# A change to a kernel

A Trainium2 kernel in Tile. Each change is traced through the code before it is run; then its result is given, and at the end why.

## The inputs

From the reference program:

~~~python
D_MODEL = 2048
BATCH = 1
SEQ = 256
DEPTH = 1
MEM_LEN = 256
D_MIX = D_MODEL
POOL_WIDTH = D_MIX // 4
POOL_WINDOWS = (2, 4, 8, 16)
POOL_GROUPS = len(POOL_WINDOWS)
POOL_GROUP_DIM = POOL_WIDTH // POOL_GROUPS
MLA_V_DIM = 128
MLA_HEADS = (D_MIX // 2) // MLA_V_DIM
MLA_NOPE_DIM = 128
MLA_ROPE_DIM = 64
MLA_QK_DIM = MLA_NOPE_DIM + MLA_ROPE_DIM
Q_LORA_RANK = 512
KV_LORA_RANK = 256
X_HEADS = 4
X_WIDTH = D_MIX // 4
X_HEAD_DIM = X_WIDTH // X_HEADS
D_FF = 5632
CONV_WIDTH = 3
ROPE_THETA = 10000.0
NORM_EPS = 1e-6
Q_BLOCK = 128
IN_COLS = POOL_WIDTH + Q_LORA_RANK + KV_LORA_RANK + MLA_ROPE_DIM + X_WIDTH
IN_SPLITS = (
    POOL_WIDTH,
    POOL_WIDTH + Q_LORA_RANK,
    POOL_WIDTH + Q_LORA_RANK + KV_LORA_RANK,
    POOL_WIDTH + Q_LORA_RANK + KV_LORA_RANK + MLA_ROPE_DIM,
)
kernel_name = "hybrid_pool_mla_memxattn_convglu"
_drawn_inputs = setup_inputs
def setup_inputs(seed: int = 0) -> dict:
    key = jax.random.key(seed)
    ks = jax.random.split(key, 24)
    f32 = jnp.float32
    L = DEPTH
    def nrm(k, shape, scale):
        return jax.random.normal(k, shape, f32) * scale
    def gain(k, n):
        return 1.0 + 0.02 * jax.random.normal(k, (L, n), f32)
    return {
        "x": nrm(ks[0], (BATCH, SEQ, D_MODEL), 1.0),
        "mem": nrm(ks[1], (BATCH, MEM_LEN, D_MODEL), 1.0),
        "g_mix": gain(ks[2], D_MODEL),
        "w_in": nrm(ks[3], (L, D_MODEL, IN_COLS), D_MODEL ** -0.5),
        "g_q_lat": gain(ks[4], Q_LORA_RANK),
        "w_q_up": nrm(ks[5], (L, Q_LORA_RANK, MLA_HEADS * MLA_QK_DIM), Q_LORA_RANK ** -0.5),
        "g_kv_lat": gain(ks[6], KV_LORA_RANK),
        "w_kv_up": nrm(ks[7], (L, KV_LORA_RANK, MLA_HEADS * (MLA_NOPE_DIM + MLA_V_DIM)), KV_LORA_RANK ** -0.5),
        "g_q_mla": gain(ks[8], MLA_QK_DIM),
        "g_k_mla": gain(ks[9], MLA_QK_DIM),
        "w_pool": nrm(ks[10], (L, POOL_GROUPS, POOL_GROUP_DIM, POOL_GROUP_DIM), POOL_GROUP_DIM ** -0.5),
        "pool_scale": 1.0 + 0.1 * jax.random.normal(ks[11], (L, POOL_WIDTH), f32),
        "g_mem": gain(ks[12], D_MODEL),
        "w_mem_kv": nrm(ks[13], (L, D_MODEL, 2 * X_WIDTH), D_MODEL ** -0.5),
        "g_q_x": gain(ks[14], X_HEAD_DIM),
        "g_k_x": gain(ks[15], X_HEAD_DIM),
        "w_o": nrm(ks[16], (L, D_MIX, D_MODEL), D_MIX ** -0.5),
        "g_ffn": gain(ks[17], D_MODEL),
        "w_gate": nrm(ks[18], (L, D_MODEL, D_FF), D_MODEL ** -0.5),
        "w_up": nrm(ks[19], (L, D_MODEL, D_FF), D_MODEL ** -0.5),
        "conv_w": nrm(ks[20], (L, CONV_WIDTH, D_FF), CONV_WIDTH ** -0.5),
        "conv_b": nrm(ks[21], (L, D_FF), 0.01),
        "w_down": nrm(ks[22], (L, D_FF, D_MODEL), D_FF ** -0.5),
    }
def setup_inputs(seed=0):
    import zlib
    import numpy as np
    out = dict(_drawn_inputs(seed))
    spreads = {}
    factors = {'g_mix': 5.477,
     'g_q_lat': 8.0,
     'g_kv_lat': 8.0,
     'g_q_mla': 8.0,
     'g_k_mla': 8.0,
     'g_mem': 8.0,
     'g_q_x': 8.0,
     'g_k_x': 8.0,
     'g_ffn': 4.067,
     'conv_b': 26.708}
    for name, (base, spread) in spreads.items():
        noise = np.random.default_rng([zlib.crc32(name.encode()), seed]).standard_normal(out[name].shape)
        drawn = base * np.exp(spread * noise) if base else spread * noise
        out[name] = __import__('jax').numpy.asarray(drawn.astype(out[name].dtype))
    for name, factor in factors.items():
        out[name] = (out[name] * factor).astype(out[name].dtype)
    return out
~~~

## The kernel

This version passes the check below. Parts that the changes do not touch are left out, as marked.

~~~python
import math
from contextlib import ExitStack
import numpy as np
import concourse.bass as bass
import concourse.tile as tile
from concourse import mybir
from concourse._compat import with_exitstack
from concourse.masks import make_causal_mask, make_identity
F32 = mybir.dt.float32
F32R = mybir.dt.float32r
BF16 = mybir.dt.bfloat16
AF = mybir.ActivationFunctionType
ALU = mybir.AluOpType
AX = mybir.AxisListType
P = 128
T = 256
NT = 2
D = 2048
KD = D // P
H = 8
NOPE = 128
ROPE = 64
QK = NOPE + ROPE
QR = 512
KVR = 256
XH = 4
XD = 128
DFF = 5632
KF = DFF // P
M = 256
EPS = 1e-6
WINDOWS = (2, 4, 8, 16)
STG = 2048
HS = 1024
NN = 512
PAIRS = KF // 2
KIND = "pSSSsSSSSSsSSSSSSSSSpp"
ORDER = (0, 1, 15, 2, 3, 16, 4, 5, 21, 17, 6, 7, 18, 8, 9, 19, 10, 11, 20, 12, 13, 14)
AWAY = (15, 16, 17, 18, 19, 20)
SEVEN = tuple(j for j, k in zip(ORDER, KIND) if k != "p")
SUMMED = tuple((c, j) for c in range(2) for j, k in zip(ORDER, KIND) if k == "S")
VEC = [
    ("g_mix", KD), ("g_ffn", KD), ("g_q_lat", QR // P), ("g_kv_lat", KVR // P),
    ("gq_nope", 1), ("gk_nope", 1), ("g_q_x", 1), ("g_k_x", 1), ("pool_scale", 4),
    ("cw0", KF), ("cw1", KF), ("cw2", KF), ("conv_b", KF),
]
VOFF = {}
_o = 0
for _n, _w in VEC:
    VOFF[_n] = _o
    _o += _w
NVEC = _o
TAB = {"cos": (0, NT * 32), "sin": (64, NT * 32), "gq": (128, 64), "gk": (192, 64), "edge": (256, 64)}
NTAB = 320
@with_exitstack
def layer(ctx, tc, xT_d, xn_d, memT_d, vec_d, tab_d, w_z_d, w_mqkr_d, w_q_d, w_kv_d, w_mem_d, w_pool_d, w_o_d,
          w_g_d, w_u_d, w_dn_d, out_d):
    nc = tc.nc
    const = ctx.enter_context(tc.tile_pool(name="const", bufs=1))
    stage = ctx.enter_context(tc.tile_pool(name="stage", bufs=1))
    psm = ctx.enter_context(tc.tile_pool(name="psm", bufs=4, space=bass.MemoryType.PSUM))
    psa = ctx.enter_context(tc.tile_pool(name="psa", bufs=4, space=bass.MemoryType.PSUM))
    uid = [0]
    def nm(s):
        uid[0] += 1
        return f"{s}_{uid[0]}"
    def ps_main():
        return psm.tile([P, 512], F32, tag="m", name=nm("psm"))
    def ps_aux():
        return psa.tile([P, 512], F32, tag="a", name=nm("psa"))
    def load_w(src, n, cut=STG, kept=False):
        raw = stage.tile([P, STG], F32, tag="wr", name=nm("wr"), bufs=3)
        for c in range(0, n, cut):
            keep(nc.sync.dma_start(raw[:, c:min(n, c + cut)], src[:, c:min(n, c + cut)]), kept)
        return raw[:]
    def keep(ins, on=True):
        return tc.keep_in_program_order(ins) if on else ins
    def split_w(raw, o, n, cut=HS, kept=False, shift=0):
        hi = stage.tile([P, HS + 64], F32R, tag="wh", name=nm("wh"), bufs=4)[:, shift:shift + HS]
        lo = stage.tile([P, HS + 64], F32R, tag="wl", name=nm("wl"), bufs=4)[:, shift:shift + HS]
        for c in range(0, n, cut):
            e = min(n, c + cut)
            keep(nc.scalar.copy(hi[:, c:e], raw[:, o + c:o + e]), kept)
            keep(nc.vector.tensor_tensor(lo[:, c:e], raw[:, o + c:o + e], hi[:, c:e].bitcast(F32), op=ALU.subtract),
                 kept)
        return hi, lo
    def two(act, k):
        if callable(act):
            return act(k)[:, 0], act(k)[:, 1]
        return act[:, k, 0:T], act[:, k, T:2 * T]
    def rounds(act, k, low):
        m = act(k)
        h, l = (m[:, 0], m[:, 1]) if len(m.shape) == 3 else (m[:, 0:T], m[:, T:2 * T])
        return (h,) if low else (h, l)
    def gemm_t(ps, raw, o, act, ks, first=True, last=True, between=None):
        ks = list(ks)
        nk = HS // P
        cs = range(0, len(ks), nk)
        for c in cs:
            kc = ks[c:c + nk]
            parts = split_w(raw, o + c * P, len(kc) * P, shift=16 if c // nk % 2 else 48)
            lows = (False, True) if c // nk % 2 == 0 else (True, False)
            for low in lows:
                for i, k in enumerate(kc):
                    for a, m in enumerate(rounds(act, k, low)):
                        nc.tensor.matmul(ps, parts[low][:, i * P:(i + 1) * P], m,
                                         start=first and c + i + a == 0 and not low,
                                         stop=last and c == cs[-1] and i == len(kc) - 1 and low == lows[1],
                                         skip_group_check=True)
            if between is not None and c == 0:
                between()
    def gemm_z(ps, raw, act, between, low_first):
        nk = HS // P
        parts = [split_w(raw, c * HS, HS, shift=16 if c else 48) for c in range(KD // nk)]
        for low in ((True, False) if low_first else (False, True)):
            for k in range(KD):
                i = k % nk
                for a, m in enumerate(rounds(act, k, low)):
                    keep(nc.tensor.matmul(ps, parts[k // nk][low][:, i * P:(i + 1) * P], m,
                                          start=k + a == 0 and low == low_first,
                                          stop=k == KD - 1 and low != low_first, skip_group_check=True))
            if low == low_first:
                between()
    def gemm_pair(pss, raws, act, between=None):
        nk = HS // P
        for s, (ps, raw) in enumerate(zip(pss, raws)):
# ... lines 127 to 129 left out
            for low in ((False, True) if s == 0 else (True, False)):
                for k in range(KD):
                    i = k % nk
                    for a, m in enumerate(rounds(act, k, low)):
                        nc.tensor.matmul(ps, parts[k // nk][low][:, i * P:(i + 1) * P], m,
                                         start=k + a == 0 and low == (s == 1), stop=k == KD - 1 and low == (s == 0),
                                         skip_group_check=True)
    def gemm_n(pss, hi, lo, act, k0, first, last, kept=False, by_span=False):
        nk, n = hi.shape[1], hi.shape[2]
        nj = len(pss[0])
# ... lines 140 to 143 left out
        for i in range(nk):
            for tt, j in order:
# ... lines 146 to 149 left out
                keep(nc.tensor.matmul(ps, xh, lo[:, i, o], start=False, stop=last and i == nk - 1), kept)
    def split_act(dst, src, scale=None, kept=False):
        h, l = (dst[:, 0], dst[:, 1]) if len(dst.shape) == 3 else (dst[:, 0:T], dst[:, T:2 * T])
        if scale is None:
            nc.scalar.copy(h, src)
            nc.vector.tensor_tensor(l, src, h.bitcast(F32), op=ALU.subtract)
        else:
            keep(nc.scalar.activation(h, src, AF.Copy, scale=scale), kept)
            keep(nc.vector.scalar_tensor_tensor(l, src, scale, h.bitcast(F32), op0=ALU.mult, op1=ALU.subtract), kept)
    vec = const.tile([P, NVEC + KD], F32, name="vec")[:, :NVEC]
    def v(name, i=0):
        o = VOFF[name] + i
        return vec[:, o:o + 1]
    eps = const.tile([P, 1], F32, name="eps")
    nc.vector.memset(eps[:], EPS)
    def rsqrt_(dst, src, scale):
        nc.scalar.activation(dst, src, AF.Sqrt, bias=eps[:], scale=scale)
        nc.vector.reciprocal(dst, dst)
    big = ctx.enter_context(tc.tile_pool(name="big", bufs=1))
    mix = ExitStack()
    mp = mix.enter_context(tc.tile_pool(name="mix", bufs=1))
    identf = mp.tile([P, P], F32, name="identf")
    identb = mp.tile([P, P], BF16, name="identb")
    cmask = mp.tile([P, P], BF16, name="cmask")
    ones = mp.tile([P, P], F32, name="ones")
    nc.vector.memset(ones[:], 1.0)
    x0 = mp.tile([P, 64 + KD * T], F32, tag="x", name="x0")
    xT = x0[:, 64:].rearrange("p (k t) -> p k t", t=T)
    small = mp.tile([P, 192], F32, name="small")
    so = [0]
    def sm(n):
        o = so[0]
        so[0] += n
        return small[:, o:o + n]
    def tok():
        return mp.tile([P, 512], F32, tag="tok", name=nm("tok"), bufs=3)
    def s4():
        return mp.tile([P, 4, T], F32, tag="s4", name=nm("s4"), bufs=2)
    class SumSq:
        def __init__(self):
            self.acc = mp.tile([P, 2, T], F32, tag="ssacc", name=nm("ssacc"), bufs=1)
            self.first = True
        def add(self, ch):
            sq = s4()
            keep(nc.scalar.activation(sq[:], ch, AF.Square))
            if self.first:
                keep(nc.vector.tensor_tensor(self.acc[:], sq[:, 0:2, :], sq[:, 2:4, :], op=ALU.add))
            else:
                for h in (0, 2):
                    keep(nc.vector.tensor_tensor(self.acc[:], self.acc[:], sq[:, h:h + 2, :], op=ALU.add))
            self.first = False
        def done(self):
            nc.vector.tensor_tensor(self.acc[:, 0, :], self.acc[:, 0, :], self.acc[:, 1, :], op=ALU.add)
            return self.acc[:, 0, :]
    def col_sums(ps, src):
        for tt in range(NT):
            nc.tensor.matmul(ps[:, tt:tt + 1], src[:, tt * P:(tt + 1) * P], ones[:, 0:1], start=True, stop=True)
    def head_sq(dst, src):
        sq = mp.tile([P, 512], F32, tag="hsq", name=nm("hsq"), bufs=2)
        s3 = sq[:, :src.shape[1] * src.shape[2]].rearrange("p (h d) -> p h d", h=src.shape[1])
        nc.scalar.activation(s3, src, AF.Square)
        nc.vector.tensor_reduce(dst, s3, axis=AX.X, op=ALU.add)
    def to_features(dst, src, tt, n, scale=None, eng=None, bank=ps_aux):
        ps = bank()
        for i in range(n):
            nc.tensor.transpose(ps[:, i * P:(i + 1) * P], src[:, i * P:(i + 1) * P], identf[:])
        d = dst[:, :, tt * P:(tt + 1) * P]
        p3 = ps[:, :n * P].rearrange("p (i t) -> p i t", t=P)
        if scale is not None:
            nc.scalar.activation(d, p3, AF.Copy, scale=scale)
        elif eng == "v":
            nc.vector.tensor_copy(d, p3)
        else:
            nc.scalar.copy(d, p3)
    KB = 12
    mgs = [big.tile([P, 2, n, T], F32R, tag=t, name="mg") for n, t in ((KB, "act"), (KD - KB, "act2"))]
    def mg(k):
        return mgs[k // KB][:, :, k % KB, :]
    xgs = [mp.tile([P, n, 2 * T], F32R, tag=t, name="xg") for n, t in ((KB, "cat"), (KD - KB, "xgt"))]
    def xg(k):
        return xgs[k // KB][:, k % KB, :]
    def xg2(k):
        return xg(k).rearrange("p (a t) -> p a t", a=2)
    raw0 = stage.tile([P, STG], F32, tag="wr", name=nm("wr"), bufs=3)[:]
# ... lines 234 to 241 left out
    warm = const.tile([P, 1], F32, name="warm")
    nc.scalar.activation(warm[:], eps[:], AF.Sqrt)
    ps = ps_aux()
    for _ in range(10):
        nc.tensor.matmul(ps[:, 0:P], ones[:], ones[:], start=True, stop=True)
    def mem_parts(a, b):
        for j in range(a, b):
            o = 64 - KD + j
            split_act(mg(j), xT[:, j, :], x0[:, o:o + 1], True)
    mv = mp.tile([P, NT, XH, XD], F32, name="mv")
    mqT = mp.tile([P, XH, T], F32, name="mqT")
    mkT = mp.tile([P, XH, M], F32, name="mkT")
    fmk, rm = sm(NT * XH), sm(2)
    ms = SumSq()
    def x_parts(a, b):
        for j in range(a, b):
            split_act(xg(j), xT[:, j, :], v("g_mix", j), True)
# ... lines 259 to 263 left out
        raw = raw0 if c == 0 else load_w(w_mem_d[c], STG, HS if c == 1 else STG)
# ... lines 265 to 280 left out
    ps = ps_aux()
    col_sums(ps, ms.done())
    rsqrt_(rm, ps[:, 0:2], 1.0 / D)
    def mem_key(tt):
        t = tok()
        t3 = t[:].rearrange("p (h d) -> p h d", d=XD)
        f = fmk[:, tt * XH:(tt + 1) * XH]
        nc.scalar.activation(t[:], pss_m[tt][0], AF.Copy, scale=rm[:, tt:tt + 1])
        head_sq(f, t3)
        rsqrt_(f, f, 1.0 / XD)
        nc.vector.tensor_tensor(t3, t3, f.unsqueeze(2).to_broadcast([P, XH, XD]), op=ALU.mult)
        to_features(mkT, t, tt, XH, None, "v", ps_main)
    def mem_val(tt):
        nc.scalar.activation(mv[:, tt], pss_m[tt][1].rearrange("p (h d) -> p h d", d=XD), AF.Copy,
                             scale=rm[:, tt:tt + 1])
    pss_m = pss
    tab = mp.tile([P, NTAB], F32, name="tab")
# ... lines 298 to 301 left out
    rot = mp.tile([P, 2, NT, 4, 32], F32, name="rot")
# ... lines 303 to 313 left out
    def x_load():
        i = len(x_pieces)
        sq = s4()[:].rearrange("p a t -> p (a t)")
        nc.gpsimd.dma_start(sq, xn_d[i // 2][:, (i % 2) * HS:(i % 2 + 1) * HS])
        x_pieces.append(sq)
    def x_square(i):
        sq = x_pieces[i]
        keep(nc.scalar.activation(sq, sq, AF.Square, accum_out=ssq_x[:, i:i + 1]))
    def x_rstd():
        keep(nc.vector.tensor_reduce(rx, ssq_x.rearrange("p (t h) -> p t h", h=2), axis=AX.X, op=ALU.add))
        rsqrt_(rx, rx, 1.0 / D)
        nc.vector.tensor_tensor(rx2, rx, rx, op=ALU.mult)
    NH = 288
    kr = mp.tile([P, NT, ROPE], F32, name="kr")
# ... lines 328 to 331 left out
        raw = load_w(w_mqkr_d[c], 2 * 576)
# ... lines 333 to 346 left out
    rxb = mp.tile([P, T], F32, name="rxb")
    def mq_done():
        x_rstd()
        for tt in range(NT):
            t = tok()
            nc.scalar.copy(t[:, 0:NH], pss[tt][0][:, :NH])
            nc.scalar.copy(t[:, NH:512], pss[tt][1][:, :512 - NH])
            nc.scalar.copy(kr[:, tt, :], pss[tt][1][:, 512 - NH:NH])
            head_sq(fmq3[:, tt], t[:].rearrange("p (h d) -> p h d", d=XD))
            nc.vector.tensor_scalar(fmq3[:, tt], fmq3[:, tt], rx2[:, tt:tt + 1], None, op0=ALU.mult)
# ... lines 357 to 362 left out
        for tt in range(NT):
            nc.vector.tensor_scalar(dx[:, tt * P:(tt + 1) * P], identf[:], rx[:, tt:tt + 1], None, op0=ALU.mult)
        ps = ps_aux()
        nc.tensor.matmul(ps[:, 0:T], ones[:], dx[:, 0:T], start=True, stop=True)
        nc.scalar.copy(rxb[:], ps[:, 0:T])
    class Head:
        def __init__(self, scores, spans, f, v_of, dst):
            self.scores, self.spans, self.f, self.v_of, self.dst = scores, spans, f, v_of, dst
            self.blocks = [(k, i) for k in range(2) for i, (a, b) in enumerate(spans) if b - a > k * P]
        def score(self):
            ps = ps_aux()
            self.scores(ps)
            p = self.p = mp.tile([P, 512], F32, tag="p", name=nm("p"), bufs=2)
            st = mp.tile([P, 8], F32, tag="st", name=nm("st"), bufs=4)
            n = len(self.spans)
            for i, (a, b) in enumerate(self.spans):
                nc.vector.tensor_reduce(st[:, i:i + 1], ps[:, a:b], axis=AX.X, op=ALU.max, negate=True)
            nc.vector.tensor_tensor(st[:, 2:2 + n], st[:, 0:n], self.f, op=ALU.mult)
            for i, (a, b) in enumerate(self.spans):
# ... lines 382 to 386 left out
        def turn(self):
            tp = ps_aux()
            for x, (k, i) in enumerate(self.blocks):
                a = self.spans[i][0]
                keep(nc.tensor.transpose(tp[:, x * P:(x + 1) * P], self.p[:, a + k * P:a + (k + 1) * P], identf[:]))
            self.pT = mp.tile([P, 512], F32, tag="pT", name=nm("pT"), bufs=2)
            nb = len(self.blocks) * P
            nc.scalar.copy(self.pT[:, :nb], tp[:, :nb])
        def values(self):
            nb = len(self.blocks) * P
            o = ps_aux()
            keep(nc.tensor.matmul(o[:, 0:T], self.v_of(0), self.pT[:, 0:T], start=True, stop=False,
                                  skip_group_check=True))
            keep(nc.tensor.matmul(o[:, 2 * T - nb:T] if nb < 2 * T else o[:, 0:T], self.v_of(1), self.pT[:, T:nb],
                                  start=False, stop=True, skip_group_check=True))
            split_act(self.dst, o[:, 0:T])
    def mem_head(h):
        def scores(ps):
            for tt in range(NT):
                keep(nc.tensor.matmul(ps[:, tt * M:(tt + 1) * M], mqT[:, h, tt * P:(tt + 1) * P], mkT[:, h, :],
                                      start=True, stop=True))
        return Head(scores, ((0, M), (M, 2 * M)), fmq3[:, :, h], lambda k: mv[:, k, h, :], catm[:, h, :])
    catm = mp.tile([P, XH, 2 * T], F32R, name="catm")
    mem_heads = [mem_head(h) for h in range(XH)]
    beside = {1: ((0, 0), (1, 0)), 2: ((0, 1),), 3: ((0, 2), (2, 0), (1, 1)), 4: ((1, 2), (3, 0), (2, 1)),
              5: ((2, 2), (3, 1)), 6: ((3, 2),)}
    def mem_steps(m):
        if m == 0:
            mq_done()
        for h, step in beside.get(m, ()):
            (mem_heads[h].score, mem_heads[h].turn, mem_heads[h].values)[step]()
        if m == 6:
            latent_scales()
    dp = ctx.enter_context(tc.tile_pool(name="dram", bufs=1, space=bass.MemoryType.DRAM))
    tsum = dp.tile([P, len(SUMMED), STG], F32, name="tsum")
    def job_place():
        return fp.tile([P, STG], F32, tag="wj", name=nm("wj"), bufs=2)[:]
    def job_load(i, raw):
        keep(nc.gpsimd.dma_start(raw, w_dn_d[SUMMED[i]]))
        return i, raw
    def job_sums(i, raw):
        r = raw.rearrange("p (b n) -> p b n", n=NN)
        for d, a, b in ((1, 0, 1), (0, 2, 0), (2, 2, 1), (3, 3, 2)):
            keep(nc.vector.tensor_tensor(r[:, d], r[:, a], r[:, b], op=ALU.subtract))
        for h in range(2):
            keep(nc.gpsimd.dma_start(tsum[:, i, h * HS:(h + 1) * HS], raw[:, h * HS:(h + 1) * HS]))
    MID = 4
    wa = big.tile([P, 3, STG], F32, tag="act", name="wa")
    wb = big.tile([P, STG], F32, tag="act2", name="wb")
    mid = []
    def mid_jobs(m):
        if m in (2, 3):
            for i in (2 * m - 4, 2 * m - 3):
                mid.append(job_load(i, wa[:, i, :] if i < 3 else wb[:]))
        if m > 2:
            job_sums(*mid.pop(0))
    zl = mp.tile([P, 6, 2 * T], F32R, tag="zl", name="zl")
    zs = mp.tile([P, 2, T], F32, name="zs")
    x1n = mp.tile([P, 64 + NT * D], F32, tag="x", name="x1n")[:, 64:].rearrange("p (t d) -> p t d", d=D)
    for m in range(6):
        raw = load_w(w_z_d[m], STG)
        if m in (1, 3):
            keep(nc.sync.dma_start(x1n[:, m // 2, :], xn_d[m // 2]))
        ps = ps_main()[:, 0:T]
        gemm_z(ps, raw, xg, lambda: mem_steps(m), m % 2 == 1)
        a = zs[:, m // 4, :]
        if m % 4 == 0:
            nc.scalar.activation(a, ps, AF.Square)
        else:
            t = mp.tile([P, T], F32, tag="zsq", name=nm("zsq"), bufs=2)
            nc.scalar.activation(t[:], ps, AF.Square)
            nc.vector.tensor_tensor(a, a, t[:], op=ALU.add)
        split_act(zl[:, m, :], ps, v("g_q_lat", m) if m < 4 else v("g_kv_lat", m - 4))
        mid_jobs(m)
    sl, sl2 = sm(4), sm(4)
    def latent_scales():
        ps = ps_aux()
        for i in range(2):
            col_sums(ps[:, 2 * i:2 * i + 2], zs[:, i, :])
        for i in range(2):
            o = slice(2 * i, 2 * i + 2)
            nc.vector.tensor_tensor(sl[:, o], ps[:, o], rx2, op=ALU.mult)
            rsqrt_(sl[:, o], sl[:, o], 1.0 / (QR if i == 0 else KVR))
            nc.vector.tensor_tensor(sl[:, o], sl[:, o], rx, op=ALU.mult)
        nc.vector.tensor_tensor(sl2, sl, sl, op=ALU.mult)
    sq_, skv, sq2, skv2 = sl[:, 0:2], sl[:, 2:4], sl2[:, 0:2], sl2[:, 2:4]
    zp = mp.tile([P, 4, T], F32, name="zp")
    wp = mp.tile([P, 4 * P], F32, name="wp")
    def pool_in(g):
        raw = load_w(w_z_d[6 + g], STG)
        ps = ps_main()[:, 0:T]
        gemm_z(ps, raw, xg, lambda: mem_steps(6 + g), False) if g == 0 else gemm_t(ps, raw, 0, xg, range(KD))
        nc.vector.tensor_tensor(zp[:, g, :], ps, rxb[:], op=ALU.mult)
    def pool_mix():
        nc.scalar.dma_start(wp[:], w_pool_d)
        cur, w = zp, 1
        for g in range(4):
            nxt = s4()
            nc.vector.tensor_copy(nxt[:, g:4, 0:w], cur[:, g:4, 0:w])
            nc.vector.tensor_tensor(nxt[:, g:4, w:T], cur[:, g:4, w:T], cur[:, g:4, 0:T - w], op=ALU.add)
            cur = nxt
            w *= 2
            s = cur[:, g, :]
            e = TAB["edge"][0] + 16 * g
            nc.vector.tensor_tensor(s[:, 0:16], s[:, 0:16], tab[:, e:e + 16], op=ALU.mult)
            nc.vector.scalar_tensor_tensor(zp[:, g, :], s, 1.0 / w, zp[:, g, :], op0=ALU.mult, op1=ALU.subtract)
    def pool_out():
        for a in range(2):
            ps = ps_aux()
            for g in (2 * a, 2 * a + 1):
                keep(nc.tensor.matmul(ps[:, (g % 2) * T:(g % 2 + 1) * T], wp[:, g * P:(g + 1) * P], zp[:, g, :],
                                      start=True, stop=True))
            for g in (2 * a, 2 * a + 1):
                split_act(cat[:, g, :], ps[:, (g % 2) * T:(g % 2 + 1) * T], v("pool_scale", g))
    qkv = big.tile([P, 24, T], F32, tag="act", name="qkv")
    qnT, knT, krT, qrT = qkv[:, 0:8], qkv[:, 8:16], qkv[:, 16:24], mqT
    nc.gpsimd.memset(krT, 0.0)
    vv = big.tile([P, 8, T], F32, tag="act2", name="vv")[:].rearrange("p a t -> p (a t)").rearrange("p (t h d) -> p t h d", t=NT, h=H)
    ssq = sm(2 * NT * H)
    ssq_n = ssq[:, 0:16].rearrange("p (t h) -> p t h", h=H)
    ssq_r = ssq[:, 16:32].rearrange("p (t h) -> p t h", h=H)
    def rotate(dst, src, s, tt, nh):
        x1, x2 = src[:, :, 0:32], src[:, :, 32:64]
        r = [rot[:, s, tt, i, :].unsqueeze(1).to_broadcast([P, nh, 32]) for i in range(4)]
        tt_ = mp.tile([P, 512], F32, tag="hsq", name=nm("rt"), bufs=2)
        t = tt_[:, :nh * 64].rearrange("p (a h d) -> p a h d", a=2, h=nh)
        for a, b, (ra, rb), op, o in ((x1, x2, (r[0], r[1]), ALU.subtract, 0), (x2, x1, (r[2], r[3]), ALU.add, 32)):
            nc.vector.tensor_tensor(t[:, 0], a, ra, op=ALU.mult)
            nc.vector.tensor_tensor(t[:, 1], b, rb, op=ALU.mult)
            nc.vector.tensor_tensor(dst[:, :, o:o + 32], t[:, 0], t[:, 1], op=op)
    def q_up(n):
        raw = load_w(w_q_d[n], STG)
        pss = [[ps_main()[:]] for _ in range(NT)]
        for i in range(2):
            hi, lo = split_w(raw, i * HS, HS)
            gemm_n(pss, hi.rearrange("p (k n) -> p k n", n=512), lo.rearrange("p (k n) -> p k n", n=512),
                   zl, 2 * i, i == 0, i == 1)
        for tt in range(NT):
            ps = pss[tt][0]
            t = tok()
            if n < 2:
                nc.scalar.copy(t[:], ps)
                head_sq(ssq_n[:, tt, 4 * n:4 * n + 4], t[:].rearrange("p (h d) -> p h d", d=NOPE))
                to_features(qnT[:, 4 * n:4 * n + 4], t, tt, 4, gqk[:, 0:1])
            else:
                t1 = tok()
                nc.scalar.copy(t1[:], ps)
                p3 = t1[:].rearrange("p (h d) -> p h d", d=ROPE)
                head_sq(ssq_r[:, tt, :], p3)
                rotate(t[:].rearrange("p (h d) -> p h d", d=ROPE), p3, 0, tt, H)
                to_features(qrT, t, tt, 4)
    sskr, fk, fkn, fkr = sm(NT), sm(NT * H), sm(NT * H), sm(NT * H)
    krr = mp.tile([P, NT, 1, ROPE], F32, name="krr")
# ... lines 540 to 543 left out
    def kv_up(n):
        raw = load_w(w_kv_d[n], STG)
        for h in range(2):
            pss = [[ps_main()[:]] for _ in range(NT)]
            hi, lo = split_w(raw, h * HS, HS)
            gemm_n(pss, hi.rearrange("p (k n) -> p k n", n=512), lo.rearrange("p (k n) -> p k n", n=512),
                   zl, 4, True, True)
            for tt in range(NT):
                ps = pss[tt][0]
                p3 = ps.rearrange("p (h d) -> p h d", d=128)
                if n == 1:
                    nc.scalar.activation(vv[:, tt, 4 * h:4 * h + 4, :], p3, AF.Copy, scale=skv[:, tt:tt + 1])
                    continue
                t = tok()
                t3 = t[:].rearrange("p (h d) -> p h d", d=NOPE)
                o = slice(tt * H + 4 * h, tt * H + 4 * h + 4)
                nc.scalar.copy(t[:], ps)
                head_sq(fk[:, o], t3)
                nc.vector.tensor_scalar(fk[:, o], fk[:, o], skv2[:, tt:tt + 1], sskr[:, tt:tt + 1],
                                        op0=ALU.mult, op1=ALU.add)
                rsqrt_(fk[:, o], fk[:, o], 1.0 / QK)
                nc.vector.tensor_scalar(fkn[:, o], fk[:, o], skv[:, tt:tt + 1], None, op0=ALU.mult)
                nc.vector.tensor_scalar(fkr[:, o], fk[:, o], rx[:, tt:tt + 1], None, op0=ALU.mult)
                nc.vector.tensor_tensor(t3, t3, fkn[:, o].unsqueeze(2).to_broadcast([P, 4, NOPE]), op=ALU.mult)
                to_features(knT[:, 4 * h:4 * h + 4], t, tt, 4, None, "v")
    pool_in(0)
    mid_jobs(6)
    q_up(2)
    pool_in(1)
    kv_up(0)
    pool_in(2)
    q_up(0)
    pool_in(3)
    cat = mp.tile([P, KB, 2 * T], F32R, tag="cat", name="cat")
    pool_mix()
    q_up(1)
    fq = sm(NT * H)
    fq3 = fq.rearrange("p (t h) -> p t h", h=H)
    nc.vector.tensor_tensor(fq, ssq[:, 0:16], ssq[:, 16:32], op=ALU.add)
    for tt in range(NT):
        nc.vector.tensor_scalar(fq3[:, tt], fq3[:, tt], sq2[:, tt:tt + 1], None, op0=ALU.mult)
    rsqrt_(fq, fq, 1.0 / QK)
    for tt in range(NT):
        nc.vector.tensor_scalar(fq3[:, tt], fq3[:, tt], sq_[:, tt:tt + 1], 1.0 / math.sqrt(QK),
                                op0=ALU.mult, op1=ALU.mult)
    kv_up(1)
    def rope_keys():
        for tt in range(NT):
            t = tok()
            nc.vector.tensor_tensor(t[:].rearrange("p (h d) -> p h d", d=ROPE), krr[:, tt].to_broadcast([P, H, ROPE]),
                                    fkr[:, tt * H:(tt + 1) * H].unsqueeze(2).to_broadcast([P, H, ROPE]), op=ALU.mult)
            ps = ps_aux()
            for i in range(4):
                nc.tensor.transpose(ps[:, i * P:(i + 1) * P], t[:, i * P:(i + 1) * P], identf[:])
            p3 = ps[:].rearrange("p (i t) -> p i t", t=P)
            k4 = krT.rearrange("p (i e) t -> p i e t", e=2)
            for e in range(2):
                r = slice(e * ROPE, (e + 1) * ROPE)
                nc.vector.tensor_copy(k4[r, :, e, tt * P:(tt + 1) * P], p3[r])
    def mla_head(h):
        def scores(ps):
            for tt, (a, n) in enumerate(((0, P), (P, 2 * P))):
                q = slice(tt * P, (tt + 1) * P)
                for l, r, o, b, e in ((qnT[:, h, q], knT[:, h, 0:n], a, True, False),
                                      (qrT[:, h // 2, q], krT[:, h, 0:n], a, False, False),
                                      (identb[:], cmask[:], a + n - P, False, True)):
                    keep(nc.tensor.matmul(ps[:, o:a + n], l, r, start=b, stop=e, skip_group_check=True))
        return Head(scores, ((0, P), (P, 3 * P)), fq3[:, :, h], lambda k: vv[:, k, h, :], cat[:, 4 + h, :])
    mla_heads = [mla_head(h) for h in range(H)]
# ... lines 613 to 631 left out
    FIRST = (1, 3, 4, 6, 7, 9, 10, 12)
    def first_load(i):
        return job_load(MID + i, mp.tile([P, STG], F32, tag=("xgt", "zl")[i % 2], name=nm("wk"))[:])
    waiting = [first_load(i) for i in range(2)]
    parts = [0]
    def first_jobs():
        if parts[0] in FIRST:
            i, raw = waiting.pop(0)
            job_sums(i, raw)
            if i + 2 < MID + len(FIRST):
                waiting.append(first_load(i + 2 - MID))
        parts[0] += 1
    def out_part(i, n, pss, c, o):
        raw = load_w(w_o_d[i, n, c], STG)
        for h in range(2):
            hi, lo = split_w(raw, h * HS, HS)
            w = [t.rearrange("p (k n) -> p k n", n=NN) for t in (hi, lo)]
            k = c * 4 + h * 2
            act, k = (cat, 4 + k) if i else (cat, k) if k < 4 else (catm, k - 4)
# ... lines 651 to 656 left out
    def out_add(n, pss):
        for tt in range(NT):
            x = x1n[:, tt, n * NN:(n + 1) * NN]
            nc.vector.tensor_tensor(x, x, pss[tt][0], op=ALU.add)
    pss = {}
    for n, c in ((0, 1), (1, 1), (0, 0), (1, 0), (2, 0), (2, 1), (3, 0), (3, 1)):
        begun = n in pss
        if not begun:
            pss[n] = [[ps_main()[:]] for _ in range(NT)]
        out_part(0, n, pss[n], c, int(begun))
        if begun:
            out_add(n, pss[n])
    x1s = dp.tile([P, NT, D], F32, name="x1s")
    h2s = [big.tile([P, 2, n, T], F32R, tag=t, name="h2") for n, t in ((KB, "act"), (KD - KB, "act2"))]
    def h2(k):
        return h2s[k // KB][:, :, k % KB, :]
    ssx = const.tile([P, NT, 4], F32, name="ssx")
    def out_done(n, pss):
        out_add(n, pss)
        for tt in range(NT):
            x = x1n[:, tt, n * NN:(n + 1) * NN]
            sq = tok()
            nc.scalar.activation(sq[:], x, AF.Square, accum_out=ssx[:, tt, n:n + 1])
            nc.gpsimd.dma_start(x1s[:, tt, n * NN:(n + 1) * NN], x)
    def turn(n):
        for m in range(4 * n, 4 * n + 4):
            ps = ps_aux()
            for tt in range(NT):
                nc.tensor.transpose(ps[:, tt * P:(tt + 1) * P], x1n[:, tt, m * P:(m + 1) * P], identf[:])
            split_act(h2(m), ps[:, 0:T], v("g_ffn", m))
# ... lines 687 to 689 left out
            out_part(1, n, pss, c, c)
        out_done(n, pss)
        if n:
            turn(n - 1)
    rc = const.tile([P, NT], F32, name="rc")
    r1 = const.tile([P, T], F32, name="r1")
    def x1_rstd():
        nc.vector.tensor_reduce(rc[:], ssx[:], axis=AX.X, op=ALU.add)
        rsqrt_(rc[:], rc[:], 1.0 / D)
        dg = tok()
        for tt in range(NT):
            nc.vector.tensor_scalar(dg[:, tt * P:(tt + 1) * P], identf[:], rc[:, tt:tt + 1], None, op0=ALU.mult)
        ps = ps_aux()
        nc.tensor.matmul(ps[:, 0:T], ones[:], dg[:, 0:T], start=True, stop=True)
        nc.scalar.copy(r1[:], ps[:, 0:T])
    aT = {}
    hold = {}
    def glu(f, psg, psu, home=None):
        g = fp.tile([P, T], F32, tag="g", name=nm("g"), bufs=1)
        keep(nc.vector.tensor_tensor(g[:], psg, r1[:], op=ALU.mult))
        gc = fp.tile([P, T], F32, tag="gc", name=nm("gc"), bufs=1)
        nc.scalar.activation(gc[:], g[:], AF.Identity, bias=v("conv_b", f), scale=v("cw2", f))
        for d, w in ((1, "cw1"), (2, "cw0")):
            nc.vector.scalar_tensor_tensor(gc[:, d:T], g[:, 0:T - d], v(w, f), gc[:, d:T], op0=ALU.mult, op1=ALU.add)
        nc.scalar.activation(gc[:], gc[:], AF.Silu)
        j, e = f // 2, f % 2
        if j not in SEVEN:
            if e == 0:
                aT[j] = fp.tile([P, 2, 2 * T], F32R, name=nm("aT"))
            nc.vector.tensor_tensor(gc[:], psu, gc[:], op=ALU.mult)
            split_act(aT[j][:, e, :], gc[:])
            return
        if e == 0:
            aT[j] = (home if j == PAIRS - 1 else away() if j in AWAY
                     else fp.tile([P, 14, P], F32R, name=nm("aS"))[:])
            hold[j] = fp.tile([P, 8, P], F32, tag="s8", name=nm("s8"), bufs=1)
        elif home is not None:
            aT[j] = home
        s = hold[j]
        o = 0 if e else 6
        nc.vector.tensor_tensor(s[:, o:o + 2, :].rearrange("p a t -> p (a t)"), psu, gc[:], op=ALU.mult)
        if e:
            for d, a, op, b in ((2, 7, ALU.add, 1), (3, 2, ALU.subtract, 6), (4, 6, ALU.subtract, 7),
                                (5, 0, ALU.subtract, 3)):
                nc.vector.tensor_tensor(s[:, d, :], s[:, a, :], s[:, b, :], op=op)
            hi, lo = (aT[j][:, i:i + 7].rearrange("p a t -> p (a t)") for i in (0, 7))
            sf = s[:, 0:7, :].rearrange("p a t -> p (a t)")
            nc.scalar.copy(hi, sf)
            nc.vector.tensor_tensor(lo, sf, hi.bitcast(F32), op=ALU.subtract)
            if j in AWAY:
                nc.gpsimd.dma_start(forms[:, AWAY.index(j)], aT[j])
    forms = dp.tile([P, len(AWAY), 14, P], F32R, name="forms")
    def away():
        return fp.tile([P, 14, P], F32R, tag="aL", name=nm("aL"), bufs=1)[:]
    raws = [load_w(w[0], STG) for w in (w_g_d, w_u_d)]
    pss = [ps_main()[:, 0:T] for _ in range(2)]
    for ps, raw in zip(pss, raws):
        gemm_t(ps, raw, 0, h2, range(8), last=False)
    turn(3)
    for i, (ps, raw) in enumerate(zip(pss, raws)):
        gemm_t(ps, raw, HS, h2, range(8, KD), first=False)
        if i == 0:
            x1_rstd()
    mix.close()
    fp = ctx.enter_context(tc.tile_pool(name="ffn", bufs=1))
    begun = MID + len(FIRST)
    job = job_load(begun, job_place())
    late = len(SUMMED) - begun
    job_at = {1 + i * (KF - 7) // (late - 1): begun + i for i in range(late)}
    for f in range(1, KF):
        rows = [load_w(w[f], STG, kept=True) for w in (w_g_d, w_u_d)]
        behind = (lambda p=pss: glu(0, *p)) if f == 1 else None
        pss = [ps_main()[:, 0:T] for _ in range(2)]
# ... lines 763 to 765 left out
        if f in job_at:
            now, n = job, job_at[f] + 1
            job = job_load(n, job_place()) if n < len(SUMMED) else None
            job_sums(*now)
    dn = big.tile([P, 12, NN], F32, tag="act", name="dn")
    aS = big.tile([P, 14, P], F32R, tag="act2", name="aS")
    glu(KF - 1, *pss, aS[:])
    cnt = [0]
    def load_dn(src, a=0):
        cnt[0] += 1
        n = cnt[0] % 6
        raw = (dn[:, 4:8].rearrange("p b n -> p (b n)") if n == 0 else job_place() if n % 3 == 1
               else stage.tile([P, STG], F32, tag="wr", name=nm("wr"), bufs=3)[:])
        nc.sync.dma_start(raw[:, a:STG], src[:, a:STG])
        return raw
    def prod(ps, a, b, first, last):
        nc.tensor.matmul(ps, a[0], b[0], start=first, stop=False)
        nc.tensor.matmul(ps, a[1], b[0], start=False, stop=False)
        nc.tensor.matmul(ps, a[0], b[1], start=False, stop=last)
    def plain(c, j, own, first, last, kept, between=None, by_bank=False):
        raw = load_dn(w_dn_d[c, j])
        ws = [split_w(raw, 0, HS, kept=kept)]
        if between is not None:
            between()
        ws.append(split_w(raw, HS, HS, kept=kept))
        order = [(k, t, n) for k in range(2) for t in range(NT) for n in range(2)]
        if by_bank:
            order.sort(key=lambda o: o[1:])
        for k, t, n in order:
            a = [aT[j][:, k, o + t * P:o + (t + 1) * P] for o in (0, T)]
            s = 1 - n
            prod(own[t, n], a, [w[:, s * NN:(s + 1) * NN] for w in ws[k]], first and k == 0, last and k == 1)
    def fetch(j):
        aT[j] = away()
        nc.gpsimd.dma_start(aT[j], forms[:, AWAY.index(j)])
    ready = {}
    def make_sums(c, j):
        raw = load_dn(w_dn_d[c, j])
        r = raw.rearrange("p (b n) -> p b n", n=NN)
        for d, a, b in ((1, r[:, 0], r[:, 1]), (0, r[:, 2], r[:, 0]), (2, r[:, 2], dn[:, 1]), (3, r[:, 3], dn[:, 2])):
            keep(nc.vector.tensor_tensor(dn[:, d], a, b, op=ALU.subtract))
        ready[c, j] = (raw, dn[:, 0:4].rearrange("p b n -> p (b n)"))
    def seven(c, j, own, com, first, last, kept, between):
        if (c, j) in SUMMED:
            raw = load_dn(w_dn_d[c, j], NN)
            sums = load_dn(tsum[:, SUMMED.index((c, j))])
        else:
            raw, sums = ready.pop((c, j))
        b11 = split_w(raw, NN, NN, kept=kept)
        b2 = split_w(raw, 2 * NN, HS, kept=kept)
        if between is not None:
            between()
        t31 = split_w(sums, 0, HS, kept=kept)
        t24 = split_w(sums, HS, HS, kept=kept)
        for (b, s), f, ps, own_ in (((b11, 0), 6, com[0], False), ((b2, 0), 5, own[0, 1], True),
                                    ((b2, 1), 0, own[0, 0], True), ((t31, 1), 2, com[1], False),
                                    ((t31, 0), 4, com[3], False), ((t24, 0), 3, com[2], False),
                                    ((t24, 1), 1, own[1, 0], True)):
            prod(ps, [aT[j][:, i + f, :] for i in (0, 7)], [w[:, s * NN:(s + 1) * NN] for w in b],
                 first and not own_, last and not own_)
    def common(c, com, step):
        v1, u2, u3, u5 = (dn[:, i, :] for i in range(4))
        if step == 0:
            for t in range(NT):
                for n in range(2):
                    o = c * HS + n * NN
                    nc.sync.dma_start(dn[:, 8 + 2 * t + n, :], x1s[:, t, o:o + NN])
        elif step == 1:
            keep(nc.scalar.copy(v1, com[0]))
            for u, a, b in ((u2, v1, com[2]), (u3, u2, com[3]), (u5, u3, com[1]), (u2, u2, com[1])):
                keep(nc.vector.tensor_tensor(u, a, b, op=ALU.add))
        else:
            for i, u in enumerate((v1, u2, u3, u5)):
                t = i // 2
                keep(nc.vector.scalar_tensor_tensor(dn[:, 8 + i, :], u, rc[:, t:t + 1], dn[:, 8 + i, :],
                                                    op0=ALU.mult, op1=ALU.add))
    def finish(c, own, eng):
        for t in range(NT):
            for n in range(2):
                o = dn[:, 8 + 2 * t + n, :]
                keep(nc.vector.scalar_tensor_tensor(o, own[t, n], rc[:, t:t + 1], o, op0=ALU.mult, op1=ALU.add))
                eng.dma_start(out_d[t][:, c * HS + n * NN:c * HS + (n + 1) * NN], o)
    done = None
    for c in range(2):
        own_ps, com_ps = (ps_main, ps_aux) if c else (ps_aux, ps_main)
        own = {(t, n): own_ps()[:] for t in range(NT) for n in range(2)}
        com = None
        rest = [j for j in ORDER if j in AWAY]
        fetch(rest.pop(0))
        for i, j in enumerate(ORDER):
            kept = c > 0 or i > 1
            between = None
            if i == 0 and done is not None:
                between = lambda o=done: finish(0, o, nc.gpsimd)
            elif i >= PAIRS - 2:
                between = lambda s=i - PAIRS + 3: common(c, com, s)
            elif KIND[i + 1] == "s":
                between = lambda j=ORDER[i + 1]: make_sums(c, j)
            if j in SEVEN:
                if com is None:
                    com = [com_ps()[:] for _ in range(4)]
                seven(c, j, own, com, j == SEVEN[0], j == SEVEN[-1], kept, between)
                if j in AWAY and rest:
                    fetch(rest.pop(0))
            else:
                plain(c, j, own, i == 0, i == PAIRS - 1, kept, between, i == PAIRS - 1)
            if i == PAIRS - 6:
                common(c, None, 0)
        done = own
    finish(1, done, nc.sync)
def _pack(**i):
    a = {n: np.asarray(x) for n, x in i.items()}
    f32 = np.float32
    def cols(w):
        k, m = w.shape[0] // P, w.shape[1] // P
        return np.ascontiguousarray(w.reshape(k, P, m, P).transpose(2, 1, 0, 3)).reshape(m, P, k * P)
    def rows(w, nk):
        k, n = w.shape[0] // P, w.shape[1]
        return np.ascontiguousarray(w.reshape(k // nk, nk, P, n).transpose(0, 2, 1, 3)).reshape(k // nk, P, nk * n)
    def feat(x):
        return np.ascontiguousarray(x.T.reshape(-1, P, x.shape[0]).transpose(1, 0, 2))
    def per_part(x):
        return x.reshape(-1, P).T
# ... lines 889 to 903 left out
    tok = lambda t: t.reshape(NT, P, half).transpose(1, 0, 2).reshape(P, NT * half)
# ... lines 905 to 932 left out
def kernel(**inputs):
# ... lines 934 to 938 left out
    for name, x in _pack(**inputs).items():
        arrays[f"in_{name}"] = x
        args.append(nc.dram_tensor(f"in_{name}", x.shape, F32, kind="ExternalInput").ap())
    args.append(nc.dram_tensor("out_t", (NT, P, D), F32, kind="ExternalOutput").ap())
# ... lines 943 to 947 left out
~~~

## The check

Each version is built for the chip and then run in the instruction-level simulator with its race detector on. The run must end, and the outputs must be finite and agree with the reference within bounds. A version can fail by a data race, a semaphore race, a deadlock, NaN or inf, wrong values, a read of memory that it has not written, or a refusal by the build. The simulator fills memory that was never written with NaN and refuses most reads of bytes that still belong to an earlier tile. Tile gives a tile its slot at its first write; tiles of one tag take their slots in the order in which the code first writes them, while other ready work may be reordered; a deadlock over slots is found when the kernel is built. The race detector takes semaphore waits and drains, with what follows from them, as order. Queue order serves between TensorE's matmuls and transposes, except in the row-tile case below; on another engine it does not order a compute instruction's write after an earlier compute instruction's read, whatever the distance. It also counts as data races, when nothing orders them, two engines on one PSUM bank and 32-partition quadrant, reads included; two matmuls from different row tiles of one tiling mode into one bank and quadrant; and two Pool instructions in which different Q7 cores both read or both write the same 16 partitions, the cores being counted from each operand's start partition. A wait on an engine's compute instruction covers its earlier compute instructions. Most reads of SBUF or PSUM bytes last written under another tensor's name are refused, padding included.

## Change 1, to the kernel above

~~~diff
--- before.py
+++ after.py
@@ -35,9 +35,10 @@
 NN = 512
 PAIRS = KF // 2
 KIND = "pSSSsSSSSSsSSSSSSSSSpp"
-ORDER = (0, 1, 15, 2, 3, 16, 4, 5, 21, 17, 6, 7, 18, 8, 9, 19, 10, 11, 20, 12, 13, 14)
-AWAY = (15, 16, 17, 18, 19, 20)
+ORDER = (0, 1, 16, 2, 3, 4, 17, 5, 21, 6, 18, 7, 8, 9, 19, 10, 11, 12, 20, 13, 14, 15)
+AWAY = (16, 17, 18, 19, 20)
 SEVEN = tuple(j for j, k in zip(ORDER, KIND) if k != "p")
+FORM = (5, 0, 6, 1, 2, 3, 4)
 SUMMED = tuple((c, j) for c in range(2) for j, k in zip(ORDER, KIND) if k == "S")
 VEC = [
     ("g_mix", KD), ("g_ffn", KD), ("g_q_lat", QR // P), ("g_kv_lat", KVR // P),
@@ -421,8 +422,8 @@
     tsum = dp.tile([P, len(SUMMED), STG], F32, name="tsum")
     def job_place():
         return fp.tile([P, STG], F32, tag="wj", name=nm("wj"), bufs=2)[:]
-    def job_load(i, raw):
-        keep(nc.gpsimd.dma_start(raw, w_dn_d[SUMMED[i]]))
+    def job_load(i, raw, eng=nc.gpsimd):
+        keep(eng.dma_start(raw, w_dn_d[SUMMED[i]]))
         return i, raw
     def job_sums(i, raw):
         r = raw.rearrange("p (b n) -> p b n", n=NN)
@@ -430,16 +431,16 @@
             keep(nc.vector.tensor_tensor(r[:, d], r[:, a], r[:, b], op=ALU.subtract))
         for h in range(2):
             keep(nc.gpsimd.dma_start(tsum[:, i, h * HS:(h + 1) * HS], raw[:, h * HS:(h + 1) * HS]))
-    MID = 4
     wa = big.tile([P, 3, STG], F32, tag="act", name="wa")
     wb = big.tile([P, STG], F32, tag="act2", name="wb")
+    mid_places = [wa[:, i, :] for i in range(3)] + [wb[:]]
+    MID = len(mid_places)
     mid = []
     def mid_jobs(m):
-        if m in (2, 3):
-            for i in (2 * m - 4, 2 * m - 3):
-                mid.append(job_load(i, wa[:, i, :] if i < 3 else wb[:]))
-        if m > 2:
-            job_sums(*mid.pop(0))
+        for i in {5: (0, 1), 6: (2,), 7: (3,)}.get(m, ()):
+            job_sums(*mid[i])
+        for i in {4: (0, 1), 5: (2, 3)}.get(m, ()):
+            mid.append(job_load(i, mid_places[i], nc.sync))
     zl = mp.tile([P, 6, 2 * T], F32R, tag="zl", name="zl")
     zs = mp.tile([P, 2, T], F32, name="zs")
     x1n = mp.tile([P, 64 + NT * D], F32, tag="x", name="x1n")[:, 64:].rearrange("p (t d) -> p t d", d=D)
@@ -500,7 +501,6 @@
                 split_act(cat[:, g, :], ps[:, (g % 2) * T:(g % 2 + 1) * T], v("pool_scale", g))
     qkv = big.tile([P, 24, T], F32, tag="act", name="qkv")
     qnT, knT, krT, qrT = qkv[:, 0:8], qkv[:, 8:16], qkv[:, 16:24], mqT
-    nc.gpsimd.memset(krT, 0.0)
     vv = big.tile([P, 8, T], F32, tag="act2", name="vv")[:].rearrange("p a t -> p (a t)").rearrange("p (t h d) -> p t h d", t=NT, h=H)
     ssq = sm(2 * NT * H)
     ssq_n = ssq[:, 0:16].rearrange("p (t h) -> p t h", h=H)
@@ -569,6 +569,8 @@
     pool_in(0)
     mid_jobs(6)
     q_up(2)
+    mid_jobs(7)
+    nc.gpsimd.memset(krT, 0.0)
     pool_in(1)
     kv_up(0)
     pool_in(2)
@@ -705,7 +707,8 @@
     aT = {}
     hold = {}
     def glu(f, psg, psu, home=None):
-        g = fp.tile([P, T], F32, tag="g", name=nm("g"), bufs=1)
+        bank = ps_aux()
+        g = bank[:, 0:T]
         keep(nc.vector.tensor_tensor(g[:], psg, r1[:], op=ALU.mult))
         gc = fp.tile([P, T], F32, tag="gc", name=nm("gc"), bufs=1)
         nc.scalar.activation(gc[:], g[:], AF.Identity, bias=v("conv_b", f), scale=v("cw2", f))
@@ -722,20 +725,25 @@
         if e == 0:
             aT[j] = (home if j == PAIRS - 1 else away() if j in AWAY
                      else fp.tile([P, 14, P], F32R, name=nm("aS"))[:])
-            hold[j] = fp.tile([P, 8, P], F32, tag="s8", name=nm("s8"), bufs=1)
+            hold[j] = fp.tile([P, 5, P], F32, tag="s5", name=nm("s5"), bufs=1), bank[:, T:T + P]
         elif home is not None:
             aT[j] = home
-        s = hold[j]
-        o = 0 if e else 6
-        nc.vector.tensor_tensor(s[:, o:o + 2, :].rearrange("p a t -> p (a t)"), psu, gc[:], op=ALU.mult)
-        if e:
-            for d, a, op, b in ((2, 7, ALU.add, 1), (3, 2, ALU.subtract, 6), (4, 6, ALU.subtract, 7),
-                                (5, 0, ALU.subtract, 3)):
-                nc.vector.tensor_tensor(s[:, d, :], s[:, a, :], s[:, b, :], op=op)
-            hi, lo = (aT[j][:, i:i + 7].rearrange("p a t -> p (a t)") for i in (0, 7))
-            sf = s[:, 0:7, :].rearrange("p a t -> p (a t)")
-            nc.scalar.copy(hi, sf)
-            nc.vector.tensor_tensor(lo, sf, hi.bitcast(F32), op=ALU.subtract)
+        s, a21 = hold[j]
+        a12, s3, s4, s5, a22 = (s[:, i, :] for i in range(5))
+        if not e:
+            nc.vector.tensor_tensor(a22, psu[:, 0:P], gc[:, 0:P], op=ALU.mult)
+            nc.vector.tensor_tensor(a21, psu[:, P:T], gc[:, P:T], op=ALU.mult)
+        else:
+            a11, s2 = bank[:, T:T + P], bank[:, T + P:2 * T]
+            for d, o in ((a11, 0), (a12, P)):
+                nc.vector.tensor_tensor(d, psu[:, o:o + P], gc[:, o:o + P], op=ALU.mult)
+            for d, a, op, b in ((s2, a21, ALU.add, a12), (s3, s2, ALU.subtract, a22), (s4, a22, ALU.subtract, a21),
+                                (s5, a11, ALU.subtract, s3)):
+                nc.vector.tensor_tensor(d, a, b, op=op)
+            for src, i, n in ((s[:].rearrange("p a t -> p (a t)"), 0, 5), (bank[:, T:2 * T], 5, 2)):
+                hi, lo = (aT[j][:, o + i:o + i + n].rearrange("p a t -> p (a t)") for o in (0, 7))
+                nc.scalar.copy(hi, src)
+                nc.vector.tensor_tensor(lo, src, hi.bitcast(F32), op=ALU.subtract)
             if j in AWAY:
                 nc.gpsimd.dma_start(forms[:, AWAY.index(j)], aT[j])
     forms = dp.tile([P, len(AWAY), 14, P], F32R, name="forms")
@@ -817,10 +825,10 @@
             between()
         t31 = split_w(sums, 0, HS, kept=kept)
         t24 = split_w(sums, HS, HS, kept=kept)
-        for (b, s), f, ps, own_ in (((b11, 0), 6, com[0], False), ((b2, 0), 5, own[0, 1], True),
-                                    ((b2, 1), 0, own[0, 0], True), ((t31, 1), 2, com[1], False),
-                                    ((t31, 0), 4, com[3], False), ((t24, 0), 3, com[2], False),
-                                    ((t24, 1), 1, own[1, 0], True)):
+        for (b, s), f, ps, own_ in (((b11, 0), FORM[6], com[0], False), ((b2, 0), FORM[5], own[0, 1], True),
+                                    ((b2, 1), FORM[0], own[0, 0], True), ((t31, 1), FORM[2], com[1], False),
+                                    ((t31, 0), FORM[4], com[3], False), ((t24, 0), FORM[3], com[2], False),
+                                    ((t24, 1), FORM[1], own[1, 0], True)):
             prod(ps, [aT[j][:, i + f, :] for i in (0, 7)], [w[:, s * NN:(s + 1) * NN] for w in b],
                  first and not own_, last and not own_)
     def common(c, com, step):
~~~

### Trace

1. The hunks in order.
 - ORDER, AWAY, FORM: the pair order changes, AWAY drops from six pairs to five (16..20), and FORM maps a form number to its slot in aT.
 - job_load gains `eng`; the pool queue remains the default.
 - mid_jobs: loads move to the sync queue at m=4 and m=5, sums to m=5, 6, 7; places are wa[0..2] and wb.
 - `nc.gpsimd.memset(krT, 0.0)` moves after q_up(2) and the new `mid_jobs(7)`.
 - glu: g moves from an SBUF tile to a psa bank (tag "a", 4 slots); s8 becomes s5 (5 blocks) plus bank columns 256..511.
 - seven: form indices pass through FORM.

2. ORDER against KIND. KIND is p S S S s S S S S S s S S S S S S S S S p p, 22 letters. The new ORDER holds 0,1,16,2,3,4,17,5,21,6,18,7,8,9,19,10,11,12,20,13,14,15: each of 0..21 once. The p pairs are 0, 14, 15; previously 0, 13, 14. The s positions 4 and 10 hold pairs 3 and 18. SEVEN has 19 members, SUMMED 2×17=34, as before. All five AWAY pairs are in SEVEN. Pair 21 = PAIRS-1 sits at index 8 and is S, so `home` serves it.

3. Does the "aL" tag (bufs=1) deadlock? In glu, `away()` is called for j=16..20 at e=0, first written at e=1, then stored. One tile is live at a time, in order. In the tail, `rest` is 16,17,18,19,20; fetch(16) precedes the loop, and each use fetches the next after `seven` at index 2, 6, 10, 14, 18. For c=1 the list restarts. aT[16] is rebound by each fetch before its use. Pair 15 is now resident as a plain aT: plain tiles have shape [P,2,512] F32R, 4096 bytes.

4. Space. Before: resident pairs were 0..14; plain were 0, 13, 14 (3×4096) and S pairs 1..12 (12×7168). After: plain 0, 14, 15 (3×4096), S pairs 1..13 (13×7168). That adds 7168 bytes per partition. Removed: g, 1024 bytes; s8 4096 becomes s5 2560, saving 1536. Net growth 7168-2560=4608 bytes. The ffn pool is allocated after `mix.close()`. Its sum: aT 12288+93184=105472; aL 7168; wj 2×8192=16384; gc 1024; s5 2560; total 132608. Other pools: stage: wr 3×8192=24576; wh and wl each 4×(1088×4=4352)=17408, so 34816; stage 59392. big: act is the largest of mg (2·12·256·4=24576), wa 24576, qkv 24576, dn 24576: 24576. act2: mg 8192, wb 8192, vv 8192, aS 7168: 8192. big 32768. const: vec width: 16+16+4+2+1+1+1+1+4+44·4=222, plus 16 = 238×4=952 bytes; eps 4, warm 4, ssx 32, rc 8, r1 1024. Lines left out may add little to const. With padding to 32 bytes: vec 960, eps 32, warm 32, ssx 32, rc 32, r1 1024 = 2112. Total 132608+59392+32768+2112=226880 bytes.

5. Does 226880 exceed the room? The Trainium skill gives 224 KiB = 229376 bytes active, and about 208 KiB = 212992 after the 16 KiB descriptor scratch. The version before has 226880-4608=222272, which exceeds 212992 and yet builds, so the scratch is not withheld in full here; lines of `kernel` that set this are left out. Against 229376 there are 2496 bytes spare after the change. Had some scratch been kept, it would be at most 7104 bytes by the old version's success; the new one fits if at most 2496 bytes are reserved. The total is close, and the reservation is in unseen lines, so this remains a risk rather than a finding.

6. psa slots with the bank held across two glu calls. `bank = ps_aux()` at e=0 is kept through a21 = bank[:,256:384] until s2 and s4 are read at e=1. The next glu takes another bank. Thus at most two or three of four slots are live. Other ps_aux users in that phase: `x1_rstd` and `turn(3)`, both earlier in code. The pss use ps_main, 4 slots, two per f. For non-SEVEN pairs the bank dies at once. At the tail, com_ps/own_ps for c=0: own takes four ps_aux, first written by the plain j=0 matmuls, after glu(43) which is earlier in code; they wait for release. Glu(43) needs nothing from them. No cycle follows.

7. Is every operand of the new bank legal? `g` is written by VectorE F32 from psg (PSUM) and r1 (SBUF): one PSUM input. gc activation reads PSUM on ScalarE. The scalar_tensor_tensor takes g (PSUM), gc (SBUF): one. a22 = psu × gc to SBUF, a21 the same into PSUM. s2 = a21 (PSUM) + a12 (SBUF): one. s3 = s2 (PSUM) - a22 (SBUF). s4 = a22 (SBUF) - a21 (PSUM). s5 = a11 (PSUM) - s3 (SBUF). The lo subtract reads the bank as src and hi in SBUF. No instruction has two PSUM inputs. `g[:]` on an AP slice is an idiom used elsewhere, as `identity` of ps slices. GpSimd never touches these.

8. Same-bank access by ScalarE and VectorE: gc activation reads bank while VectorE reads or writes it? The activation waits on g, and the VectorE shifts wait on gc. At e=1, `nc.scalar.copy(hi, src)` of bank columns 256..511, then VectorE lo waits for hi. The e=0 a21 write against the activation read: a21 depends on gc. Cross-bank hold: the e=0 bank is read by s2 and s4 at e=1 on VectorE only. With s5 in SBUF, the first copy touches only SBUF. Tile also serialises same-bank pairs of two engines.

9. Forms. s5 order is a12, s3, s4, s5, a22 in slots 0..4; bank gives a11, s2 in slots 5, 6. Old numbering: form 0 = a11, 1 = a12, 2 = s2, 3 = s3, 4 = s4, 5 = s5, 6 = a22 (old e=0 wrote o=6: slots 6 and 7 = a22, a21). The e=1 values were slots 0, 1. FORM=(5,0,6,1,2,3,4): 0→5, 1→0, 2→6, 3→1, 4→2, 5→3, 6→4. All match. The old arithmetic s2=7+1, s3=2-6, s4=6-7, s5=0-3 equals the new. lo at offset 7 uses the same `o` in the generator; the slices `o + i:o + i + n` cover 0..4 and 5..6. The loop variable `o` inside the generator shadows harmlessly. a22 is taken from gc columns 0..127, as slot 6 was.

10. Middle jobs. m=4: load 0, 1; m=5: sums 0, 1, then load 2, 3; m=6: sum 2; m=7: sum 3. mid holds four entries. Each sum follows its load. wa's act slot needs mg released; mg is read in the memory GEMM before. qkv (act) first written: q_up(2) writes qrT = mqT, ssq_r, not qkv, so krT's memset after mid_jobs(7) is its first write, after wa's last access. vv's first write is kv_up(1), after wb's last. If the memset stayed, wa would still be live at job 2. The sync queue holds loads in program order: load at m=4 is kept among load_w DMAs, and waits for mg, long finished.

11. qrT is mqT: mem_heads read mqT at m up to 5; q_up(2) writes later, unchanged. krT rope write by VectorE follows the memset via tracked dependency. wa load 2 at m=5 goes to wa[:,2], not shared with 0 and 1. Later job numbering: MID=4 as before; FIRST uses MID+i, begun=12, late=22: unchanged, and the jobs follow SUMMED by index.

12. make_sums under the new ORDER: (c,3) and (c,18) are absent from SUMMED and reach `ready`. Pair 18's fetch precedes its use. Forms DRAM has five entries, indexed by AWAY.index. Pair 13 is now seven-form with weights packed by `_pack`, whose lines are left out; w_dn_d is one layout for every (c, j), and `plain` handles its halves by s=1-n, so no kind-dependent packing shows in what is printed.

13. Weighing. Forms, operands, slot orders and the moved memset all close. The riskiest new access is the held a21 read at e=1 from the previous bank, closed by `hold[j]` keeping that tile accessed until s4 with four psa slots. The remaining doubt is the 4608 bytes of growth, with 2496 to spare against the active size. The forecast is a pass, with a build refusal for space as the alternative.

Verdict before the run: it passes the check (chance of passing: 77 in 100).

### Result

The version passed the check.

## Why change 1 passed

A near version deadlocked:

~~~text
DeadlockException: Deadlock detected!
Tile qkv_1386 (needed by I-1387, InstMemset from kernel.py::504) is waiting for a slot of tag 'act' of pool 'big' (bufs=1); all of that tag's slots are held by wa_844.
Tile psa_248_1843 (needed by I-1844, InstMatmult from kernel.py::216) is waiting for a slot of tag 'a' of pool 'psa' (bufs=4); all of that tag's slots are held by psa_219_1667, psa_222_1684, psa_229_1719, psa_232_1736.
Tile tok_272_1989 (needed by I-1990, InstTensorCopy from kernel.py::529) is waiting for a slot of tag 'tok' of pool 'mix' (bufs=3); all of that tag's slots are held by tok_246_1838, tok_249_1849, tok_269_1978.
[cut]
~~~

From that version to this one:

~~~diff
--- before.py
+++ after.py
@@ -502,5 +502,4 @@
     qkv = big.tile([P, 24, T], F32, tag="act", name="qkv")
     qnT, knT, krT, qrT = qkv[:, 0:8], qkv[:, 8:16], qkv[:, 16:24], mqT
-    nc.gpsimd.memset(krT, 0.0)
     vv = big.tile([P, 8, T], F32, tag="act2", name="vv")[:].rearrange("p a t -> p (a t)").rearrange("p (t h d) -> p t h d", t=NT, h=H)
     ssq = sm(2 * NT * H)
@@ -572,4 +571,5 @@
     q_up(2)
     mid_jobs(7)
+    nc.gpsimd.memset(krT, 0.0)
     pool_in(1)
     kv_up(0)
~~~

The easiest place to break is the single "act" slot of `big` (bufs=1), shared by `wa` and `qkv`. The new `mid_jobs` sums job 2, which lies in `wa[:, 2]`, only at `mid_jobs(6)`, after `pool_in(0)`. The first write of `qkv` asks for the slot, so it has to follow that sum and its store to `tsum`.

The moved `nc.gpsimd.memset(krT, 0.0)`, now after `mid_jobs(7)`, keeps this. Before it, `q_up(2)` writes, besides scratch tiles, only `qrT`, which is `mqT`, and `ssq_r`. The first `knT` write comes later, in `kv_up(0)`.

The near version left the memset beside the declaration of `qkv`. Its message says the memset waits for 'act', held by `wa_844`. The holder still needs job 2's sum and a store on the same gpsimd queue, both written after the memset; that the queue order closes the cycle is likely, since the message prints no order. The 'psa' and 'tok' waits are likely consequences.

In the kernel before, the memset stood early but job 2 was popped at m=5, and the job at m=6 was job 3, in `wb`. The rule that the first write takes the slot comes from the check; the holder comes from the message.

On a chip. No chip run of this version is shown, and a pass in the simulator leaves that open.

The trace in hindsight. Step 10 decided it: "If the memset stayed, wa would still be live at job 2". It did not name the gpsimd store written behind the memset.

False details:
- Step 10, "load at m=4 is kept among load_w DMAs": `load_w(w_z_d[m], STG)` has kept=False; the job loads and `x1n` loads carry keep.
- Step 11, "mem_heads read mqT at m up to 5": by `beside` the scores, which alone read `mqT`, run at m=1, 3 and 4 only, so the last is m=4.
- Step 7, "as `identity` of ps slices": the printed code has no such name.
- Step 3, a fetch of the next after `seven` at index 18: `rest` is empty by then, so the fetches in the loop follow indices 2, 6, 10 and 14 only.

The form map and the 226880-byte sum recount correctly. The pass settles the space doubt of steps 4 and 5 and the packing assumed in step 12; both rested on left-out lines, as did the release of `mg` in step 10.

To carry over. When jobs that use a bufs=1 tile are moved later, check that the first write of the next tile with that tag comes after the last of them in the code, a memset on the queue that also carries their stores included.
